# A change to a kernel

A Trainium2 kernel in raw Bass. Each change is traced through the code before it is run; then its result is given, and at the end why.

## The inputs

From the reference program:

~~~python
D_MODEL = 1024
BATCH = 1
SEQ = 512
DEPTH = 2
CHUNK = 64
N_A_LAYERS = DEPTH // 2
N_B_LAYERS = DEPTH - N_A_LAYERS
MIX_WIDTH = D_MODEL
MEM_TOKENS = 256
MEM_HEADS = 4
MEM_WIDTH = D_MODEL // 4
MEM_HEAD_DIM = MEM_WIDTH // MEM_HEADS
A_WIDTH = MIX_WIDTH - MEM_WIDTH
A_HEADS = 4
A_HEAD_DIM = A_WIDTH // A_HEADS
A_CONV = 4
B_HEAD_DIM = 64
B_HEADS = A_WIDTH // B_HEAD_DIM
B_WIDTH = B_HEADS * B_HEAD_DIM
BAND_CHUNKS = 9
BAND = BAND_CHUNKS * CHUNK
KV_PAD = BAND - CHUNK
MAX_REL = 128
REL_SIZE = MAX_REL + CHUNK
D_FF = ((8 * D_MODEL // 3 + 127) // 128) * 128
FFN_CONV = 3
A_IN = 4 * A_WIDTH + 2 * A_HEADS + MEM_WIDTH
B_IN = B_WIDTH + MEM_WIDTH
EPS = 1e-6
DEPTH_2 = 1
QBLOCK = 128
MIX_WIDTH_2 = D_MODEL
DIFF_HEADS = 4
DIFF_DH = 64
DIFF_VD = 2 * DIFF_DH
FOX_HEADS = 8
FOX_DH = 64
ROPE_THETA = 500000.0
ROPE_DIM = DIFF_DH // 4
D_FF_2 = ((8 * D_MODEL // 3 + 255) // 256) * 256
EPS_2 = 1e-5
NEG = -1e30
DIFF_QK_W = DIFF_HEADS * 2 * DIFF_DH
def setup_inputs(seed=0):
    out = dict(first_inputs(seed))
    for name, value in second_inputs(seed + 1).items():
        if name != "x":
            out[name + "_2"] = value
    return out
def setup_inputs(seed=0):
    import zlib
    import numpy as np
    out = dict(_drawn_inputs(seed))
    spreads = {}
    factors = {'a_conv_b': 5.89,
     'ffn_conv_b': 3.694,
     'norm1_g_2': 3.664,
     'lam_q1_2': 198.712,
     'lam_k1_2': 3.925,
     'lam_q2_2': 24.067,
     'subln_g_2': 14.808,
     'norm2_g_2': 4.481,
     'normf_g_2': 23.194,
     'lam_k2_2': 5.022}
    for name, (base, spread) in spreads.items():
        noise = np.random.default_rng([zlib.crc32(name.encode()), seed]).standard_normal(out[name].shape)
        drawn = base * np.exp(spread * noise) if base else spread * noise
        out[name] = __import__('jax').numpy.asarray(drawn.astype(out[name].dtype))
    for name, factor in factors.items():
        out[name] = (out[name] * factor).astype(out[name].dtype)
    return out
~~~

## The kernel

This version passes the check below. Parts that the changes do not touch are left out, as marked.

~~~python
from contextlib import ExitStack
from functools import partial
import numpy as np
import concourse.bass as bass
from concourse import mybir
F32 = mybir.dt.float32
F32R = mybir.dt.float32r
BF16 = mybir.dt.bfloat16
ALU = mybir.AluOpType
ACT = mybir.ActivationFunctionType
AX = mybir.AxisListType
NEG = -1e30
# ... lines 13 to 69 left out
def wino_plan(up, upo, gate, gateo, down, idx, i):
# ... lines 71 to 78 left out
    for role in dict.fromkeys(roles):
        if role[0] == "D":
            _, g, c = role
            k0, nk = group_tiles(g)
            ncl = CHUNK // nk
            piece = (down, idx, k0, 1, nk, ncl * c, ncl)
# ... lines 85 to 89 left out
    k0, nk = group_tiles(5)
    out += [(down, idx, k0, nk, 512 * mg, 512, (i, "T", mg)) for mg in (0, 1)]
    return out
def ffn_plan(up, upo, gate, gateo, down, idx, i):
# ... lines 94 to 96 left out
    for j0, j1, ks in ((0, 6, ((0, 4), (4, 4), (8, 4))), (6, 11, ((12, 4), (16, 3), (19, 3)))):
# ... lines 98 to 100 left out
        for mg in range(2):
            for k0, nk in ks:
                out.append((down, idx, k0, nk, 512 * mg, 512))
# ... lines 104 to 156 left out
    at, before, held, pos = {}, {}, {}, 0
# ... lines 158 to 160 left out
        at[item] = pos % W_SLOTS
        before[item] = []
# ... lines 163 to 172 left out
    for at, (kind, x) in enumerate(ITEMS):
# ... lines 174 to 183 left out
    place, count, before = {}, {}, {}
# ... lines 185 to 198 left out
        before[n] = [held[h] for h in halves if held[h] is not None]
# ... lines 200 to 208 left out
    at, out = 0, {}
# ... lines 210 to 221 left out
    at = {t: (L, bi, off) for t, L, bi, off in lay}
    out = []
    for x, t in seq:
        L, bi, off = at[t]
# ... lines 226 to 230 left out
    ps = []
# ... lines 232 to 246 left out
def pieces(hd):
    t = 3 * (hd // 2)
    if hd % 2 == 0:
        return [(t, slice(0, 128), 256 * hd), (t + 1, slice(0, 64), 256 * hd + 128)]
    return [(t + 2, slice(0, 128), 256 * hd + 128), (t + 1, slice(64, 128), 256 * hd)]
# ... lines 252 to 259 left out
def order():
# ... lines 261 to 384 left out
    def soft(stage, gens, per, before=None, between=None, after_probs=None):
        us = SOFT[stage]
        n = len(us)
        for p in range(n + 2):
# ... lines 389 to 413 left out
            if 1 <= p <= n and 0 in us[p - 1]["turned"]:
                put("turn", stage, p - 1, 0)
# ... lines 416 to 418 left out
            if 1 <= p <= n:
                put("turn", stage, p - 1, 1)
# ... lines 421 to 455 left out
    def ffn_wino(i, end):
# ... lines 457 to 506 left out
        for x in SEQUENCE:
            conv_ahead(len(UNITS))
            if x[0] == "d":
                _, g, c = x
                put("wd", i, g, c)
                used((i, "d", g, c))
                pop()
                ms = list(part_tiles(g, c))
                put("wx", i, g, ms[0:2])
                if ms[2:]:
                    later([], [("wx", i, g, ms[2:])])
# ... lines 518 to 533 left out
        hread = ("wq", i, NSU - 1, 4)
        if i == 2:
            put("sqrt_table")
        for mg in (0, 1):
# ... lines 538 to 540 left out
            for gi, ks in TAIL[mg]:
                for mi in range(4):
                    put("wtail", i, mg, gi, mi, n, ks)
                    if gi == 2:
                        put("res_ffn", i, 1, 4 * mg + mi, hread)
# ... lines 546 to 548 left out
    def ffn(i, acts, end):
# ... lines 550 to 553 left out
        for half, (j0, j1, ks) in enumerate(HALVES):
# ... lines 555 to 560 left out
            for mg in range(2):
                k0 = 0
                for gi, nk in enumerate(ks):
                    n = take()
                    for mi in range(4):
                        put("down", i, half, mg, gi, mi, n, k0, nk)
                        if gi == 2:
                            put("res_ffn", i, half, 4 * mg + mi, hread if half else None)
                    done.add(n)
                    k0 += nk
# ... lines 571 to 741 left out
    def mark(self, engine, kind, *name):
        self.n[kind] = self.n.get(kind, 0) + 1
        self.value[(kind,) + name] = self.n[kind]
        self.latest[engine] = (kind, self.n[kind])
        return self.sems.get(kind), 1
    def at(self, kind, *name):
        if not self.sems:
            return None, 0
        return self.sems[kind], self.value[(kind,) + name]
# ... lines 751 to 760 left out
    def wait_ge(self, sem, value):
        if sem is not None and self.passed.get(sem.name, 0) < value:
            self.passed[sem.name] = value
            self.e.wait_ge(sem, value)
# ... lines 765 to 770 left out
def program(nc, wall, xt, memt, colsd, biasd, consts, rope, gatew, out):
    ctx = ExitStack()
    with ctx:
# ... lines 774 to 776 left out
        at = ev.at
# ... lines 778 to 900 left out
        ps = [ctx.enter_context(nc.psum_tensor(f"ps{i}", [128, 512], F32)) for i in range(8)]
# ... lines 902 to 904 left out
        def col(name, i=0, n=1, p=slice(0, 128)):
# ... lines 906 to 993 left out
        def weights(n, nk):
            x = W_AT["unit", n] // 2
            size = UNITS[n][3] * UNITS[n][5]
            return [v[x][:, 0:size].rearrange("p (k c) -> p k c", k=nk) for v in (WH, WL)]
# ... lines 998 to 1006 left out
        def moving(q, p):
            if q in (1, 2, 3, 7):
                k = 2 * p + int(q in (2, 3))
                t = slice(256, 512) if q in (3, 7) else slice(0, 256)
# ... lines 1011 to 1021 left out
        BANK, FREED = {}, {}
# ... lines 1023 to 1025 left out
        def tensor(e):
# ... lines 1027 to 1056 left out
            def out_part(stage, b, n, c, ks, key, alone=False):
                seq = list(range(8)) if alone else OUT_ORDER[stage][0]
                W = weights(n, 8)
                for k in ks:
# ... lines 1061 to 1064 left out
                    for i, (ww, x) in enumerate(((W[0], H), (W[0], L), (W[1], H))):
                        mm = e.matmul(ps[b][:, :], ww[:, k, c:c + 128], x, start=(k == seq[0] and i == 0),
                                      stop=(k == seq[-1] and i == 2))
                mm.then_inc(*mark(*key))
            for what, *a in STEPS:
# ... lines 1070 to 1074 left out
                elif what == "mk_first":
# ... lines 1076 to 1079 left out
                    for k in range(8):
# ... lines 1081 to 1087 left out
                        for m in (0, 1):
                            for i, (ww, x) in enumerate(((W[0], mHA), (W[0], mLA), (W[1], mHA))):
                                mm = e.matmul(ps[bs[m]][:, 0:256], ww[:, k, 128 * m:128 * m + 128], x[:, k, :],
# ... lines 1091 to 1094 left out
                elif what == "gate_products":
# ... lines 1096 to 1100 left out
                    for k in range(8):
# ... lines 1102 to 1105 left out
                        r = slice(32 * (k % 4), 32 * (k % 4) + 32)
# ... lines 1107 to 1110 left out
                elif what == "fm":
# ... lines 1112 to 1117 left out
                    for k in range(8):
# ... lines 1119 to 1121 left out
                        for i, (ww, x) in enumerate(((W[0], H), (W[0], L), (W[1], H))):
                            mm = e.matmul(ps[b][:, 0:N], ww[:, k, c:c + 128], x[:, k, 0:N],
# ... lines 1124 to 1126 left out
                elif what == "tm":
# ... lines 1128 to 1133 left out
                    for t in (t0, t0 + 1):
                        o = ps[b][:, (t - t0) * 256:(t - t0) * 256 + 256]
                        for k in range(8):
# ... lines 1137 to 1139 left out
                            for i, (ww, x) in enumerate(((W[0], H), (W[1], H), (W[0], L))):
                                mm = e.matmul(o, x[:, k, t * 128:t * 128 + 128], ww[:, k, :],
# ... lines 1142 to 1144 left out
                elif what == "dv_rows":
# ... lines 1146 to 1152 left out
                    for kx in range(4):
                        k = 4 * part + kx
                        w.wait_ge(*at(*weights_at(n, kx)))
                        for x in normed("n1", k):
                            w.wait_ge(*at(*x))
                        for i, (ww, x) in enumerate(((W[0], hH), (W[1], hH), (W[0], hL))):
                            mm = e.matmul(ps[b][:, :], x[:, k, t * 128:t * 128 + 128], ww[:, kx, :],
# ... lines 1160 to 1237 left out
                elif what == "scores":
# ... lines 1239 to 1247 left out
                    for x, t, L, key, c, opens, last in u["order"]:
# ... lines 1249 to 1251 left out
                        r = slice(64 * x, 64 * x + 64)
# ... lines 1253 to 1261 left out
                elif what == "turn":
# ... lines 1263 to 1279 left out
                elif what == "values":
# ... lines 1281 to 1291 left out
                    for n, (j, L, bi, off) in enumerate(sorted(u["jlay"])):
                        for x in u["turned"]:
                            r = slice(0, 128) if kind == "od" else slice(64 * x, 64 * x + 64)
# ... lines 1295 to 1298 left out
                elif what == "m_scores":
                    h0 = a[0]
                    bs = {}
                    for hd in (h0, h0 + 1):
                        for bi in range(3):
                            bs[hd, bi] = bank(("ms", hd, bi), ("mP", hd, M_ENDS[bi]))
# ... lines 1305 to 1344 left out
                elif what == "m_spread":
# ... lines 1346 to 1351 left out
                    for x in (0, 1):
                        r = slice(32 * x, 32 * x + 32)
# ... lines 1354 to 1361 left out
                            w.wait_ge(*at(*before))
                    if what == "out_first":
                        out_part(stage, b, n, c, seq[:early], ("outa", stage, m))
                    elif what == "out_mid":
                        out_part(stage, BANK[("out", stage, m)], n, c, seq[early:7], ("outb", stage, m))
                    elif what == "out_rest":
                        b = BANK[("out", stage, m)]
                        out_part(stage, b, n, c, seq[7 if m < 2 else early:], ("out", stage, m))
                        turns.append(b)
                    else:
                        out_part(stage, b, n, c, list(range(8)), ("out", stage, m), True)
                    if what in ("out_rest", "out_all"):
                        FREED["unit", n] = ("out", stage, m)
                elif what == "down":
                    i, half, mg, gi, mi, n, k0, nk = a
                    m = 4 * mg + mi
                    W = weights(n, nk)
                    if gi == 0:
                        if mi == 0:
                            held = [bank(("down", i, half, 4 * mg + x), ("xf", i, half, 4 * mg + x))
                                    for x in range(4)]
                        if held[mi][1]:
                            w.wait_ge(*at(*held[mi][1]))
                    b = BANK[("down", i, half, m)]
                    last = (i, half, m, gi) == (2, 1, 7, 2)
                    first, end = 2 if last else 0, 1 if (i, half, m, gi) == (2, 1, 7, 1) else 2
                    for h, t in enumerate((slice(0, 256), slice(256, 512)) if last else (slice(0, 512),)):
                        if last:
                            b, before = bank(("down", "last", h), ("xf", "half", h))
                            if before:
                                w.wait_ge(*at(*before))
                        for kx in range(nk):
                            k = k0 + kx
                            w.wait_ge(*at(*weights_at(n, kx)))
                            w.wait_ge(*at("fH", i, half, k))
                            w.wait_ge(*at("fL", i, half, k))
                            for p, (ww, x) in enumerate(((W[0], F[i]["H"]), (W[0], F[i]["L"]), (W[1], F[i]["H"]))):
                                mm = e.matmul(ps[b][:, t], ww[:, kx, mi * 128:mi * 128 + 128], x[:, k, t],
                                              start=(gi == first and kx == 0 and p == 0),
                                              stop=(gi == end and kx == nk - 1 and p == 2))
                        if last and h == 0:
                            mm.then_inc(*mark("down", "half"))
                    mm.then_inc(*mark("down", i, half, mg, gi, mi))
                    FREED["unit", n] = ("down", i, half, mg, gi, mi)
                elif what == "wp":
                    i, st, pn = a
                    c = CHUNK_AT[i, "q", st, pn]
                    kind = {1: "wA", 6: "wA", 7: "wA", 4: "wA", 5: "wD", 3: "wD", 2: "wB"}[pn]
                    opens = pn in (1, 5, 2)
                    if opens:
                        b, before = bank((kind, i, st), {"wA": ("wg", "z", 0), "wD": ("wg", "c12"), "wB": ("wg", "c11")}[kind] + (i, st),
                                         hold=kind == "wA")
                        if before:
                            w.wait_ge(*at(*before))
                    b = BANK[kind, i, st]
                    if not opens:
                        w.wait_ge(*at("wcopy", i, st, {6: 1, 7: 6, 4: 7, 3: 5}[pn]))
                    w.wait_ge(*at("wl", "c", c))
                    W = [x.rearrange("p (k c) -> p k c", k=4) for x in chunk_slot(c)]
                    for p in range(4):
                        w.wait_ge(*at(*moving_at(i, pn, p)))
                        H, L = moving(pn, p)
                        for u in (0, 1):
                            for n, (ww, x) in enumerate(((W[0], H), (W[0], L), (W[1], H))):
                                mm = e.matmul(ps[b][:, 256 * u:256 * u + 256], ww[:, p, 128 * u:128 * u + 128], x,
                                              start=(opens and p == 0 and u == 0 and n == 0),
                                              stop=(p == 3 and u == 1 and n == 2), skip_group_check=True)
                    mm.then_inc(*mark("wq", i, st, pn))
                    FREED["chunk", c] = ("wq", i, st, pn)
                    if pn == 4:
                        turns.append(b)
                elif what == "wd":
                    i, g, part = a
                    c = CHUNK_AT[i, "d", g, part]
                    k0, nk = group_tiles(g)
                    w.wait_ge(*at("wl", "c", c))
                    W = [x.rearrange("p (k c) -> p k c", k=nk) for x in chunk_slot(c)]
                    ms = list(part_tiles(g, part))
                    for pair in (ms[0:2], ms[2:4]):
                        for m in pair:
# ... lines 1442 to 1458 stand in the diff
                    m = 4 * mg + mi
                    k0, nk = group_tiles(5)
                    W = weights(n, nk)
                    opens = gi == TAIL[mg][0][0]
                    if opens and mi == 0:
                        held = [bank(("down", i, 1, 4 * mg + x), ("xf", i, 1, 4 * mg + x)) for x in range(4)]
                    if opens and held[mi][1]:
                        w.wait_ge(*at(*held[mi][1]))
                    b = BANK[("down", i, 1, m)]
                    halved = i == 2 and m == 7
                    for h, t in enumerate((slice(0, 256), slice(256, 512)) if halved and gi == 2 else (slice(0, 512),)):
                        if halved and gi == 2:
                            b, before = bank(("down", "last", h), ("xf", "half", h))
                            if before:
                                w.wait_ge(*at(*before))
                        for kx in ks:
                            f = k0 + kx
                            w.wait_ge(*at(*weights_at(n, kx)))
                            w.wait_ge(*at("wg", "L", i, f // 2))
                            for p, (ww, x) in enumerate(((W[0], FH), (W[0], FL), (W[1], FH))):
                                mm = e.matmul(ps[b][:, t], ww[:, kx, mi * 128:mi * 128 + 128], x[:, f % 8, t],
                                              start=(p == 0 and (kx == 0 or (halved and kx == ks[0]))),
                                              stop=(p == 2 and (kx == nk - 1 or (halved and kx == ks[-1]))))
                        if halved and gi == 2 and h == 0:
                            mm.then_inc(*mark("down", "half"))
                    mm.then_inc(*mark("down", i, 1, mg, gi, mi))
                    FREED["unit", n] = ("down", i, 1, mg, gi, mi)
                elif what == "fg_later":
                    b, before = bank("fgf", ("fgD", "z"))
                    if before:
                        w.wait_ge(*at(*before))
                    w.wait_ge(*at("fgG"))
                    e.matmul(ps[b][0:8, :], gsum[:, :], Gf[:, :], start=True, stop=True).then_inc(*mark("fgates"))
                elif what == "lam_later":
                    b, before = bank("lam", ("lamE",))
                    if before:
                        w.wait_ge(*at(*before))
                    w.wait_ge(s_K if ev.sems else None, 16)
                    w.wait_ge(*at("lamD", "prod"))
                    e.matmul(ps[b][:, 0:2], ones[0:64, :], small[0:64, 8:10], start=True, stop=True).then_inc(
                        *mark("lamS"))
                elif what == "od_two":
                    b, before = bank("odn", ("odD", "m"))
                    if before:
                        w.wait_ge(*at(*before))
                    for hd in range(4):
                        w.wait_ge(*at("odsq", hd))
                    for hd in range(4):
                        mm = e.matmul(ps[b][32 * hd:32 * hd + 32, :], ones[:, 0:32], od_sq[hd][:, :], start=True,
                                      stop=True)
                    mm.then_inc(*mark("odsum"))
                elif what == "od_spread":
                    w.wait_ge(*at("odD", "t"))
                    for hd in a:
                        b, before = bank(("odr", hd), ("odD", hd, "y"))
                        if before:
                            w.wait_ge(*at(*before))
                    for hd in a:
                        r = slice(32 * hd, 32 * hd + 32)
                        e.matmul(ps[BANK[("odr", hd)]][:, :], pick[r, :], sq[1][r, :], start=True, stop=True).then_inc(
                            *mark("odspread", hd))
        def scalar(e):
            w, mark = Lane(e), partial(ev.mark, "act")
            for what, *a in STEPS:
                if what == "start":
                    src = memt.rearrange("p (k t) -> p k t", k=8)
                    for i in range(4):
                        e.dma_start(mrA[:, 2 * i:2 * i + 2, :], src[:, 2 * i:2 * i + 2, :]).then_inc(s_mem[i], 16)
                    w.wait_ge(*at("eps", 1))
                    e.activation(small[:, 62:63], small[:, 60:61], ACT.Copy).then_inc(*mark("wh", "warm"))
                elif what == "fence":
                    ev.join("act", a[0])
                    for eng in ("pe", "dve", "pool"):
                        w.wait_ge(*ev.joined_at(eng, a[0]))
                elif what == "conv":
                    n, x = a
                    size = WOFF[n + 1] - WOFF[n]
                    parts = last_part(n) + 1
                    if n == 0:
                        w.wait_ge(s_first[x] if ev.sems else None, 16)
# ... lines 1539 to 1542 left out
                    c = slice(x * size // parts, (x + 1) * size // parts)
# ... lines 1544 to 1590 left out
                elif what == "wx":
                    i, g, ms = a
                    for m in ms:
# ... lines 1594 to 1598 left out
                        w.wait_ge(*at("wq", "d", i, g, m))
                        e.activation(part[m % 2][:, :], ps[BANK["wd", i, g, m]][:, :], ACT.Copy).then_inc(
                            *mark("wcopy", "x", i, g, m))
                elif what == "wcopy":
                    i, st, pn = a
                    dst = {1: held_q1, 5: held_q5, 6: held_v, 7: held_w}[pn]
                    w.wait_ge(*at("wq", i, st, pn))
# ... lines 1606 to 1631 left out
                elif what == "wz":
# ... lines 1633 to 1635 left out
                    if st >= 4:
                        w.wait_ge(*at("wq", "d", i, group_of(st - 4), 7))
# ... lines 1638 to 1719 left out
                elif what == "m_row":
# ... lines 1721 to 1731 left out
                    else:
# ... lines 1733 to 1740 left out
                        r = slice(64, 128) if hd % 2 == 0 else slice(0, 64)
# ... lines 1742 to 1800 left out
                elif what == "turn":
# ... lines 1802 to 1825 left out
                elif what == "m_den":
                    hd = a[0]
                    r = slice(64, 128) if hd % 2 == 0 else slice(0, 64)
# ... lines 1829 to 1875 left out
                elif what == "res_ffn":
# ... lines 1877 to 1880 left out
                    if i == 2 and m == 7:
                        w.wait_ge(*at("accD", st, 5))
                        for h in (0, 1):
                            w.wait_ge(*at("xf", "half", h))
                            c = slice(256 * h, 256 * h + 256)
# ... lines 1886 to 1970 left out
        def vector(e):
# ... lines 1972 to 2000 left out
            for what, *a in STEPS:
# ... lines 2002 to 2007 left out
                elif what == "conv":
# ... lines 2009 to 2011 left out
                    c = slice(x * size // parts, (x + 1) * size // parts)
# ... lines 2013 to 2093 left out
                        e.tensor_tensor(yz[:, :, :], yz[:, :, :], R, ALU.mult).then_inc(*mark("wg", "y", i, st))
# ... lines 2095 to 2101 left out
                elif what == "wc12":
                    i, st = a
                    w.wait_ge(*at("wq", i, st, 3))
# ... lines 2105 to 2109 left out
                elif what == "wc11":
                    i, st = a
                    w.wait_ge(*at("wq", i, st, 2))
# ... lines 2113 to 2123 left out
                    e.tensor_tensor(gs[:, :, :], gs[:, :, :], R, ALU.mult).then_inc(*mark("wg", "r", i, st))
# ... lines 2125 to 2147 left out
                    e.tensor_tensor(yz[:, :, :], yz[:, :, :], R, ALU.mult).then_inc(*mark("wg", "y", i, st))
                elif what == "wz":
# ... lines 2150 to 2155 left out
                    w.wait_ge(*at("wq", i, st, 4))
# ... lines 2157 to 2244 left out
                elif what == "gates_later":
                    w.wait_ge(*at("gates", "f"))
                    e.tensor_scalar(gz, ps[BANK["gf"]][0:4, :], col("gf", p=slice(0, 4)), None, ALU.add).then_inc(
# ... lines 2248 to 2251 left out
                elif what == "gates_sums":
# ... lines 2253 to 2261 left out
                    e.tensor_scalar(gt, ps[BANK["gi"]][0:4, :], col("gi", p=slice(0, 4)), None, ALU.add).then_inc(
# ... lines 2263 to 2355 left out
                elif what == "turn":
# ... lines 2357 to 2381 left out
                elif what == "m_scores":
                    for hd in (a[0], a[0] + 1):
                        P = Pm[hd % 3]
                        w.wait_ge(*at("mEb", hd))
                        for j, L, bi, off in JL:
                            o = bi * 512 + off
                            w.wait_ge(*at("mscores", hd, M_ENDS[bi]))
                            e.scalar_tensor_tensor(out=P[:, o:o + L], in0=ps[BANK[("ms", hd, bi)]][:, off:off + L],
                                                   scalar=SC, in1=P[:, o:o + L], op0=ALU.mult,
                                                   op1=ALU.mult).then_inc(*mark("mP", hd, j))
                elif what == "m_values":
                    hd = a[0]
                    t, r, _ = pieces(hd)[1]
                    rd = slice(64, 128) if hd % 2 == 0 else slice(0, 64)
# ... lines 2396 to 2465 left out
                elif what == "res_ffn":
# ... lines 2467 to 2475 left out
                    if (i, half, m) == (2, 1, 7):
                        w.wait_ge(*at("xf", i, half, 7))
                        for h in (0, 1):
                            c = slice(256 * h, 256 * h + 256)
# ... lines 2480 to 2507 left out
                elif what == "lam":
# ... lines 2509 to 2512 left out
                    e.tensor_tensor(small[0:64, 8:10], col("lam", 0, 2, slice(0, 64)), col("lam", 2, 2, slice(0, 64)),
# ... lines 2514 to 2525 left out
                elif what == "fg_later":
                    z, t = g3[0][:, :], g3[1][:, :]
                    w.wait_ge(*at("fgates"))
                    e.tensor_scalar(z, ps[BANK["fgf"]][0:8, :], col("bf", p=slice(0, 8)), None, ALU.add).then_inc(
# ... lines 2530 to 2591 left out
                elif what == "store":
                    for h, k, n in STORES:
# ... lines 2594 to 2596 left out
                        c = slice(256 * h, 256 * h + 256)
# ... lines 2598 to 2606 left out
        def gpsimd(e):
            w, mark = Lane(e), partial(ev.mark, "pool")
            for what, *a in STEPS:
# ... lines 2610 to 2694 left out
                    e.tensor_tensor(F[i]["L"][:, k, :], F[i]["Z"][m % 2][:, :], F[i]["H"][:, k, :].bitcast(F32),
                                    ALU.subtract).then_inc(*mark("fL", i, int(half), k))
                elif what == "wx":
                    i, g, ms = a
                    for m in ms:
# ... lines 2700 to 2732 left out
        def sync(e):
# ... lines 2734 to 2760 left out
            for h, k, n in STORES:
                w.wait_ge(*at("yD", h, 7 if k + n == 8 else k))
                c = slice(256 * h, 256 * h + 256)
# ... lines 2764 to 2842 left out
def kernel(**inputs):
# ... lines 2844 to 2847 left out
    for u in plan():
        for name, idx, k0, step, nk, c0, ncl in u[1] if u[0] == "part" else [u[0:3] + (1,) + u[3:6]]:
            w = z[name] if idx is None else z[name][idx]
            w = w.reshape(-1, 128, w.shape[1])[k0:k0 + step * (nk - 1) + 1:step, :, c0:c0 + ncl]
            parts.append(w.transpose(1, 0, 2).reshape(128, nk * ncl))
# ... lines 2853 to 2890 left out
~~~

## The check

Each version is built for the chip and then run in the instruction-level simulator with its race detector on. The run must end, and the outputs must be finite and agree with the reference within bounds. A version can fail by a data race, a semaphore race, a deadlock, NaN or inf, wrong values, a read of memory that it has not written, or a refusal by the build. The simulator fills memory that was never written with NaN and refuses most reads of bytes that still belong to an earlier tile. The race detector takes semaphore waits and drains, with what follows from them, as order. Queue order serves between TensorE's matmuls and transposes, except in the row-tile case below; on another engine it does not order a compute instruction's write after an earlier compute instruction's read, whatever the distance. It also counts as data races, when nothing orders them, two engines on one PSUM bank and 32-partition quadrant, reads included; two matmuls from different row tiles of one tiling mode into one bank and quadrant; and two Pool instructions in which different Q7 cores both read or both write the same 16 partitions, the cores being counted from each operand's start partition. A wait on an engine's compute instruction covers its earlier compute instructions. Most reads of SBUF or PSUM bytes last written under another tensor's name are refused, padding included.

## Change 1, to the kernel above

~~~diff
--- before.py
+++ after.py
@@ -1442,17 +1442,22 @@
                             b, before = bank(("wd", i, g, m), ("wcopy", "x", i, g, m))
                             if before:
                                 w.wait_ge(*at(*before))
-                        for kx in range(nk):
-                            f = k0 + kx
-                            w.wait_ge(*at("wg", "L", i, f // 2))
-                            for m in pair:
-                                mi = m - ms[0]
+                        for turn in (0, 1):
+                            for kx in range(nk):
+                                f = k0 + kx
+                                w.wait_ge(*at("wg", "L", i, f // 2))
                                 for n, (ww, x) in enumerate(((W[0], FH), (W[0], FL), (W[1], FH))):
-                                    mm = e.matmul(ps[BANK["wd", i, g, m]][:, :], ww[:, kx, mi * 128:mi * 128 + 128],
-                                                  x[:, f % 8, :], start=(kx == 0 and n == 0),
-                                                  stop=(kx == nk - 1 and n == 2))
-                                if kx == nk - 1:
-                                    mm.then_inc(*mark("wq", "d", i, g, m))
+                                    for m in pair:
+                                        mi = m - ms[0]
+                                        h = (m - pair[0]) ^ turn
+                                        r = slice(64 * h, 64 * h + 64)
+                                        if turn and kx == 0 and n == 0:
+                                            w.wait_ge(*at("wq", "half", i, g, m))
+                                        mm = e.matmul(ps[BANK["wd", i, g, m]][:, :], ww[r, kx, mi * 128:mi * 128 + 128],
+                                                      x[r, f % 8, :], start=(turn == 0 and kx == 0 and n == 0),
+                                                      stop=(turn == 1 and kx == nk - 1 and n == 2))
+                                        if kx == nk - 1 and n == 2:
+                                            mm.then_inc(*mark("wq", "d" if turn else "half", i, g, m))
                     FREED["chunk", c] = ("wq", "d", i, g, ms[-1])
                 elif what == "wtail":
                     i, mg, gi, mi, n, ks = a
~~~

### Trace

1. The diff has one hunk, inside the TensorE branch `elif what == "wd":`. It adds an outer loop `for turn in (0, 1)`, so `kx` runs twice per pair. The loops over `n` and `m` swap places. Both operands become 64-partition slices: `ww[r, kx, ...]` and `x[r, f % 8, :]`, with `r = slice(64 * h, 64 * h + 64)` and `h = (m - pair[0]) ^ turn`. The `start` and `stop` conditions gain `turn`. A TensorE wait on `at("wq", "half", i, g, m)` is added, with a new increment under the name `("wq", "half", i, g, m)`. The increment for `("wq", "d", i, g, m)` moves to turn 1. Buffers touched are the chunk slot halves `W[0]`, `W[1]`, the arrays `FH`, `FL`, and the PSUM banks `BANK["wd", i, g, m]`. No allocation changes.

2. Coverage of the contraction. For a pair (0, 1), with `pair[0]` = 0:
 - turn 0, m=0: h=0, partitions 0-63
 - turn 0, m=1: h=1, partitions 64-127
 - turn 1, m=0: h = 0^1 = 1, partitions 64-127
 - turn 1, m=1: h = 1^1 = 0, partitions 0-63

 Each m therefore sums both halves once for every `kx` and every n. For a pair (2, 3) the difference `m - pair[0]` is again 0 and 1, provided `part_tiles` yields consecutive tiles. Its body is left out, but the old and new column offset `mi = m - ms[0]` already supposes that. The products are those of the old code in another summation order, so only rounding moves.

3. Pairs of odd size. If `ms[2:4]` is empty, the loop over m does nothing and `pair[0]` is never evaluated, because it sits inside `for m in pair`. If a pair holds one tile, h is 0 and then 1, which still covers all 128 partitions. Neither case breaks.

4. Accumulation flags. With nk=4, say, m=0 issues 4·3 = 12 matmuls in turn 0 and 12 in turn 1. `start` holds only at turn 0, kx 0, n 0. `stop` holds only at turn 1, kx 3, n 2. Could the second half restart the sum? No: the condition includes `turn == 0`. Could the partner's `start` clear this bank's bits? The Trainium skill's PSUM page says a first matmul clears bits over the whole 2 KiB bank in the quadrants written, so the two groups must lie in different banks. They are named `BANK["wd", i, g, m]` per m, taken by separate `bank(...)` calls. The old code already interleaved the pair's groups per `kx`, each with its own `start` over all 512 columns, so a shared bank would have given wrong sums there. The output is `[:, :]` of 128 partitions, so all four quadrants of each bank are started at once.

5. Row tiles. Operands starting at partition 0 and at partition 64 with K=64 land in row tiles 0 and 64. Two matmuls from different row tiles of one tiling mode into one bank and quadrant are a conflict unless ordered, and queue order does not serve. During turn 0, m=0 writes bank A from tile 0 and m=1 writes bank B from tile 64: different banks. During turn 1, m=0 writes bank A from tile 64 and m=1 writes bank B from tile 0. So the crossing is in bank A, and likewise in bank B: last turn-0 write (kx = nk-1, n=2) against first turn-1 write. Which line orders it?

6. Tracing the semaphore. Let the count of kind "wq" before the pair be v. In turn 0 at kx = nk-1, n=2, the line `mm.then_inc(*mark("wq", "d" if turn else "half", i, g, m))` gives m=0 the value v+1 and m=1 the value v+2. In turn 1 at kx 0, n 0, m=0: `w.wait_ge(*at("wq", "half", i, g, m))` waits for v+1, then the matmul into A is issued. Next m=1 waits for v+2, then the matmul into B. Each wait stands directly before the first matmul of the other row tile in that bank, and it covers all earlier writes to it. Later turn-1 matmuls follow these waits in the stream. The `Lane` skips a wait only if `passed` already holds a value as large. Before this point v+1 cannot have been waited for, since it was just marked, so both waits are emitted.

7. Could the wait hang TensorE on itself? The increments v+1 and v+2 hang on matmuls issued earlier in the same stream, attached to engine instructions and thus fired at completion. Nothing in turn 1 is needed for them. The `wg L` waits inside turn 0 for all `kx` were also all met before the old group's end; in turn 1 they repeat an already passed value and emit nothing. There is no cycle.

8. Could different increments meet the wait? In the printed lines kind "wq" is marked only in `tensor`, and matmuls complete in program order, as the tensor-engine page states. So count v+1 means exactly the half of m=0. The names `("wq", "half", i, g, m)` and `("wq", "d", i, g, m)` differ in their second item, and neither clashes with `("wq", i, st, pn)`. Other waits look values up through `at`, so the higher numbering carries through to them. `at` with no `sems` returns `None, 0`, so a pass that only records is safe too.

9. Readers and releases. ScalarE's copy in `wx` waits on `at("wq", "d", i, g, m)`, now put on turn 1, kx = nk-1, n=2, which is the matmul with `stop`. It is the last write to that bank, and the half before it was awaited. `FREED["chunk", c]` names `ms[-1]`, whose turn-1 last matmul is the last of all, since m is innermost; the slot is not refilled early. `wz` with `at("wq", "d", i, group_of(st - 4), 7)` guards `FH`/`FL` reuse; tile 7 is likewise last of its pair, and a wait covers earlier instructions, m=6 included.

10. The next and previous occupants of the banks. The wait on `before`, `("wcopy", "x", i, g, m)` for a wd tile's successor, remains ahead of both turns. That copy itself waits for "d", so any later full-array matmul into the bank is ordered after both row tiles. The pair (2, 3) uses other accumulations, each with its own waits.

11. Legality and names. Start partitions 0 and 64 are allowed row positions, and lhsT and rhs share r. Each element's dtype is unchanged. Partition slices of 64 on stationary operands appear in the kept `scores` branch too, though its matmul is left out. `W` comes from `rearrange("p (k c) -> p k c")`, so slicing dim 0 is a plain partition slice. `ww[r]` reads the same bytes as before under the same name. The locals `r`, `h` and `turn` overwrite nothing used later in this branch; `c`, `k0`, `nk` and `ms` survive to the `FREED` line.

12. Weighing. No certain or possible fault was met. The riskiest new access is the first turn-1 matmul into a bank that the other row tile wrote in turn 0; `w.wait_ge(*at("wq", "half", i, g, m))`, placed per m right before it, closes that. A remaining doubt is the builder's treatment of an accumulation group that spans two row tiles, on which the Trainium skill does not say anything adverse. The forecast is that the version should pass.

Verdict before the run: it passes the check (chance of passing: 85 in 100).

### Result

The version passed the check. It also gave the right result on a Trainium2 chip.

## Why change 1 passed

A near version failed with a data race:

~~~text
PsumBankConflict: PSUM bank conflict (core 0): PE WRITE(ps2) and the earlier PE WRITE(ps2) both use PSUM bank 2, partitions 0-31, and nothing orders them: the earlier instruction is PE instruction #1419 and engine PE is only synchronized with PE instructions through #1360. PSUM collision: two Tensor Engine matmuls from different row tiles (stationary operands at SBUF partitions 0 and 64, tiling mode 64x128) write the same PSUM bank quadrant (partitions 0-127 and 0-127) without ordering. The PE array runs different row tiles of one tiling mode concurrently; on trn2 this is NRT error 1004 (PSUM_COLLISION) at 4 or more fp32 columns per matmul and silently wrong sums at 1-2 columns.
[cut]
~~~

From that version to this one:

~~~diff
--- before.py
+++ after.py
@@ -1452,9 +1452,11 @@
                                         h = (m - pair[0]) ^ turn
                                         r = slice(64 * h, 64 * h + 64)
+                                        if turn and kx == 0 and n == 0:
+                                            w.wait_ge(*at("wq", "half", i, g, m))
                                         mm = e.matmul(ps[BANK["wd", i, g, m]][:, :], ww[r, kx, mi * 128:mi * 128 + 128],
                                                       x[r, f % 8, :], start=(turn == 0 and kx == 0 and n == 0),
                                                       stop=(turn == 1 and kx == nk - 1 and n == 2))
-                                        if turn and kx == nk - 1 and n == 2:
-                                            mm.then_inc(*mark("wq", "d", i, g, m))
+                                        if kx == nk - 1 and n == 2:
+                                            mm.then_inc(*mark("wq", "d" if turn else "half", i, g, m))
                     FREED["chunk", c] = ("wq", "d", i, g, ms[-1])
                 elif what == "wtail":
~~~

The change could most easily break where one bank passes from one row tile to the other. With `h = (m - pair[0]) ^ turn`, the first tile of a pair is multiplied on partitions 0-63 in turn 0 and 64-127 in turn 1; its partner goes the other way. Within a turn the two tiles use different names `BANK["wd", i, g, m]`, but across turns each bank is written from both row tiles.

The rule is in the check's text, the PSUM page and the message: matmuls from different row tiles of one tiling mode must not write one bank and quadrant unordered, and queue order does not serve. The line that orders them is `w.wait_ge(*at("wq", "half", i, g, m))`, directly before each bank's first turn-1 matmul. It waits for the increment on that bank's last turn-0 matmul.

The near version lacked that wait and incremented only `if turn and kx == nk - 1 and n == 2`. Its message names two PE writes to `ps2`, stationary operands at partitions 0 and 64, with PE "only synchronized with PE instructions through #1360" while the earlier write is #1419. Those are likely a turn-0 and a turn-1 matmul of one tile; the message does not name the code line.

This version passed the check and gave the right result on a chip.

The trace in hindsight. Steps 5 and 6 decided it: they find the same-bank crossing and close it with the per-tile wait, counts v+1 and v+2.

Step 12's phrase "on which the Trainium skill does not say anything adverse" is wrong for a group that is not ordered between its row tiles. The PSUM page does say that different row tiles may not access one bank at the same time and reports error 1004 for it, as step 5 had noted; the ordered group is what passes.

Step 4 infers separate banks partly from the old code; the `bank` body is left out. Step 2 rests on the unseen `part_tiles`, and step 11 leans on the unseen `scores` matmul. The pass settles the doubt about a group spanning two row tiles, for this program in the check and on the chip.

To carry over. When a matmul group is split over row tiles of one tiling mode that write the same PSUM bank and quadrant, check that a semaphore wait that covers the last matmul of one row tile, or an explicit drain, stands before the first matmul of the other into that bank, since TensorE queue order does not serve there.
